# A change to a kernel

A Trainium2 kernel in raw Bass. Each change is traced through the code before it is run; then its result is given, and at the end why.

## The inputs

From the reference program:

~~~python
D_MODEL = 1024
BATCH = 1
SEQ = 1024
DEPTH = 2
DEC_BATCH = 8
DEC_SEQ = 8
PAST_LEN = 1024
PAGE_SIZE = 128
N_A_LAYERS = DEPTH // 2
N_B_LAYERS = DEPTH - N_A_LAYERS
N_HEADS = 16
HEAD_DIM = D_MODEL // N_HEADS
CONV_WIDTH = 3
D_FF = -(-8 * D_MODEL // (3 * 256)) * 256
PLE_DIM = 256
Q_BLOCK = 128
EPS = 1e-6
FORGET_BIAS_INIT = 3.0
kernel_name = "yoco_shortconv_forgetting_attn_step"
_drawn_inputs = setup_inputs
def setup_inputs(seed: int = 0) -> dict:
    key = jax.random.key(seed)
    ks = jax.random.split(key, 28)
    n_pages = PAST_LEN // PAGE_SIZE
    n_used = DEC_BATCH * n_pages
    n_pool = n_used + n_used // 4
    def nrm(k, shape, scale):
        return jax.random.normal(k, shape, jnp.float32) * scale
    return {
        'x_prompt': nrm(ks[0], (BATCH, SEQ, D_MODEL), 1.0),
        'x_sample': nrm(ks[1], (DEC_BATCH, DEC_SEQ, D_MODEL), 1.0),
        'state_conv': nrm(ks[2], (N_A_LAYERS, DEC_BATCH, CONV_WIDTH - 1, D_MODEL), 1.0),
        'cache_k': nrm(ks[3], (n_pool, PAGE_SIZE, N_HEADS, HEAD_DIM), 1.0),
        'cache_v': nrm(ks[4], (n_pool, PAGE_SIZE, N_HEADS, HEAD_DIM), 1.0),
        'cache_logf': jax.nn.log_sigmoid(FORGET_BIAS_INIT + nrm(ks[5], (n_pool, PAGE_SIZE, N_HEADS), 1.0)),
        'page_table': jax.random.permutation(ks[6], n_pool)[:n_used].reshape(DEC_BATCH, n_pages).astype(jnp.int32),
        'p_prompt': nrm(ks[7], (DEPTH, BATCH, SEQ, PLE_DIM), 1.0),
        'p_sample': nrm(ks[8], (DEPTH, DEC_BATCH, DEC_SEQ, PLE_DIM), 1.0),
        'norm_g': 1.0 + nrm(ks[9], (DEPTH, 4, D_MODEL), 0.02),
        'w_in': nrm(ks[10], (N_A_LAYERS, D_MODEL, 3 * D_MODEL), D_MODEL ** -0.5),
        'w_conv': nrm(ks[11], (N_A_LAYERS, CONV_WIDTH, D_MODEL), CONV_WIDTH ** -0.5),
        'w_out': nrm(ks[12], (N_A_LAYERS, D_MODEL, D_MODEL), D_MODEL ** -0.5),
        'g_kv': 1.0 + nrm(ks[13], (D_MODEL,), 0.02),
        'w_k': nrm(ks[14], (D_MODEL, D_MODEL), D_MODEL ** -0.5),
        'w_v': nrm(ks[15], (D_MODEL, D_MODEL), D_MODEL ** -0.5),
        'w_f': nrm(ks[16], (D_MODEL, N_HEADS), D_MODEL ** -0.5),
        'b_f': FORGET_BIAS_INIT + nrm(ks[17], (N_HEADS,), 0.1),
        'w_q': nrm(ks[18], (N_B_LAYERS, D_MODEL, D_MODEL), D_MODEL ** -0.5),
        'w_o': nrm(ks[19], (N_B_LAYERS, D_MODEL, D_MODEL), D_MODEL ** -0.5),
        'w_gate': nrm(ks[20], (DEPTH, D_MODEL, D_FF), D_MODEL ** -0.5),
        'w_up': nrm(ks[21], (DEPTH, D_MODEL, D_FF), D_MODEL ** -0.5),
        'w_down': nrm(ks[22], (DEPTH, D_FF, D_MODEL), D_FF ** -0.5),
        'w_ple': nrm(ks[23], (DEPTH, PLE_DIM, D_MODEL), PLE_DIM ** -0.5),
        'w_ple_gate': nrm(ks[24], (DEPTH, D_MODEL, D_MODEL), D_MODEL ** -0.5),
    }
def setup_inputs(seed=0):
    import zlib
    import numpy as np
    out = dict(_drawn_inputs(seed))
    spreads = {}
    factors = {'g_kv': 2.74}
    for name, (base, spread) in spreads.items():
        noise = np.random.default_rng([zlib.crc32(name.encode()), seed]).standard_normal(out[name].shape)
        drawn = base * np.exp(spread * noise) if base else spread * noise
        out[name] = __import__('jax').numpy.asarray(drawn.astype(out[name].dtype))
    for name, factor in factors.items():
        out[name] = (out[name] * factor).astype(out[name].dtype)
    return out
~~~

## The kernel

This version passes the check below. Parts that the changes do not touch are left out, as marked.

~~~python
from contextlib import ExitStack
import concourse.bass as bass
from concourse import mybir
F32 = mybir.dt.float32
F32R = mybir.dt.float32r
I32 = mybir.dt.int32
ALU = mybir.AluOpType
ACT = mybir.ActivationFunctionType
AX_X = mybir.AxisListType.X
ds = bass.ds
P = 128
D = 1024
C = D // P
SEQ = 1024
NB, NQ = 8, 8
NS = NB * NQ
T = SEQ + NS
H, DH = 16, 64
# ... lines 19 to 25 left out
NT = len(TILES)
TOKB = [(128 * i, 128) for i in range(8)] + [(SEQ, NS)]
NTB = len(TOKB)
# ... lines 29 to 31 left out
SLAB0, BLK0 = {}, {}
_s = _b = 0
for _name, _ns, _nb in STAGES:
    SLAB0[_name], BLK0[_name] = _s, _b
    _s, _b = _s + _ns, _b + _nb
SLABS, BLKS = _s, _b
RAWS = 2
HLS = 2
# ... lines 40 to 48 left out
ROW_G, ROW_KV, ROW_CONV, ROW_STATE, NVEC = 0, 8, 9, 12, 28
REG = C * T * 4
B0 = 16640
A_H, A_XH, A_XL, A_Y, A_G = (B0 + i * REG for i in range(5))
A_RAW = B0 + 5 * REG
A_WH = A_RAW + RAWS * 4096
A_WL = A_WH + HLS * 4096
A_STG = A_WL + HLS * 4096
A_MISC = A_STG + 8192
def trunk(nc, ins, outs):
# ... lines 59 to 63 left out
    kT_dram = nc.dram_tensor("kT_scratch", [D, T], F32).ap()
    fsum_dram = nc.dram_tensor("fsum_scratch", [2, H, SEQ], F32R).ap()
    def sb(name, shape, dt, off):
        return nc.alloc_sbuf_tensor_at(name, shape, dt, offset=off)
# ... lines 68 to 72 left out
    vT = sb("vT", [P, C, T], F32, A_Y)
    qo = sb("qo", [P, C, T], F32, A_G)
# ... lines 75 to 114 left out
    ident = misc("ident", [P, P])
# ... lines 116 to 124 left out
    lf = misc("lf", [P, NTB, H])
    bf = misc("bf", [H, 1])
    ptab = misc("ptab", [1, NB * NPG], I32)
    segm = misc("segm", [H, NS])
    one16 = misc("one16", [H, 1])
    fsum_new = misc("fsum_new", [H, NS])
    conv_rows = sb("conv_rows", [2 + 2 * NB, D], F32, A_STG)
    fz = sb("fz", [H, T], F32, A_G + 6 * T * 4)
    flog = sb("flog", [H, T], F32, A_G + 7 * T * 4)
    k_raw = sb("k_raw", [P, SEQ], F32, A_RAW + 4096)
    q_raw = sb("q_raw", [P, SEQ], F32, A_WH + 4096)
    k_hh = [sb(f"k_hh{i}", [P, SEQ], F32R, A_XH + 16384 * i) for i in range(2)]
# ... lines 137 to 153 stand in the diff
    sprob = sb("sprob", [P, NK + NS], F32, A_Y)
    o_rows = sb("o_rows", [P, 2 * P], F32, A_WL + 4096)
    sstat = sb("sstat", [P, 8], F32, A_Y + 4704)
    kpage = [sb(f"kpage{i}", [P, D], F32, A_Y + 4736 + 4096 * i) for i in range(4)]
    k_newT = sb("k_newT", [P, C, NS], F32, A_Y + 21120)
    lf_page = sb("lf_page", [P, NPG, H], F32, A_Y + 23168)
    nexpand = sb("nexpand", [H, P], F32, A_Y + 23680)
    qsel = sb("qsel", [NQ, P], F32, A_Y + 24192)
# ... lines 162 to 171 left out
    with ExitStack() as ctx:
        psum = ctx.enter_context(nc.psum_tensor("psum", [P, 8, 512], F32))
        def sem(name):
            return ctx.enter_context(nc.semaphore(name))
        def acc(b, t):
            return psum[:, 3 * (b % 2) + t, 0:TILES[t][1]]
        raw_landed = [sem(f"raw_landed{i}") for i in range(RAWS)]
        hi_ready = sem("hi_ready")
        lo_ready = sem("lo_ready")
        slab_used = sem("slab_used")
        acc_ready = sem("acc_ready")
        acc_free = sem("acc_free")
        consts = sem("consts")
# ... lines 185 to 189 left out
        rows_stored = [sem(f"rows_stored{i}") for i in range(2)]
# ... lines 191 to 207 left out
        kT_stored = sem("kT_stored")
        wf_landed, wf_hi_s, wf_lo_s = sem("wf_landed"), sem("wf_hi_s"), sem("wf_lo_s")
        f_acc, f_z = sem("f_acc"), sem("f_z")
        f_act, f_step = sem("f_act"), sem("f_step")
        f_stored = sem("f_stored")
        f_tr = sem("f_tr")
# ... lines 214 to 226 stand in the diff
        vpage_landed = [sem(f"vpage_landed{i}") for i in range(NPG)]
        lfpage_landed = sem("lfpage_landed")
        qbd_zero, qbd_ready = sem("qbd_zero"), sem("qbd_ready")
# ... lines 230 to 236 left out
        passed = sem("passed")
        block = ctx.enter_context(nc.Block())
        TR_X, TR_K, TR_V, TR_Y = 0, NTB, 2 * NTB, 3 * NTB
        ROWS0 = {TR_K: 0, TR_V: NTB - 8, TR_Y: NTB + 1}
        QBS = (7, 6, 1, 0, 5, 4, 3, 2)
        NI = len(QBS)
        NITEMS, NPAIRS = NI * H, NI * H // 2
        NG, HEADG = [], 0
# ... lines 245 to 254 left out
        def s_view(i):
            nk = (QBS[i % NI] + 1) * P
            b = S_AT[i % NI]
            return psum[:, b, 0:nk] if nk <= 512 else psum[:, b:b + 2, :].rearrange("p a b -> p (a b)")[:, 0:nk]
        def groups(i):
            nb = QBS[i % NI] + 1
            g = HEADG * (i // NI) + NG[i % NI]
# ... lines 262 to 271 stand in the diff
            if isinstance(b, int) and b == 0:
                return 13, 7, 6
            return b * 21 + 10, b * 11 + 5, b * 10 + 5
# ... lines 275 to 279 left out
        def _(sp):
            def cols(w, c0, n=P, k=C):
                return w[:, ds(c0, n)].rearrange("(k p) n -> p k n", p=P)
            def load(n, slot, src, k, width):
                if isinstance(n, int) and n < RAWS:
                    pass
                else:
                    sp.wait_ge(lo_ready, n + 1)
                sp.dma_start(raw[slot][:, :].rearrange("p (k n) -> p k n", k=k), src)\
                    .then_inc(raw_landed[slot], 16)
            def plain(name, w, skip=0, take=C):
                for m in range(skip, take):
                    load(SLAB0[name] + m, m % 2, cols(w, m * P), C, P)
# ... lines 293 to 317 left out
            def ple(layer):
                rows = w_ple[layer].rearrange("(k p) n -> p k n", p=P)
                for u in range(2):
                    load(SLAB0[f"pp{layer}"] + u, u, rows[:, :, u * 512:(u + 1) * 512], 2, 512)
                plain(f"pg{layer}", w_ple_gate[layer])
            ffn("ffn0", 0)
            ple(0)
            plain("k", w_k)
            plain("q", w_q[0])
            plain("v", w_v)
# ... lines 328 to 333 stand in the diff
                for pg in range(NPG):
                    sp.wait_ge(kpage_used, b * NPG + (pg + 1))
                    page = sp.value_load(ptab[0:1, ds(b * NPG + pg, 1)], min_val=0, max_val=POOL - 1)
                    sp.dma_start(kpage[pg % 4][:, :], k_pages[ds(page, 1)].rearrange("o t d -> (o t) d"))\
                        .then_inc(kpage_landed[pg % 4], 16)
            sp.wait_ge(so_taken, 4 * NB)
            plain("o", w_o[0], 1)
# ... lines 341 to 343 left out
        def _(pool):
            def mask(t, pattern, base, cm, op=ALU.is_ge, fill=MASKED):
                pool.affine_select(out=t, in_=t, compare_op=op, fill=fill, base=base, pattern=pattern,
                                   channel_multiplier=cm).then_inc(consts, 1)
            for tb, (t0, n) in enumerate(TOKB):
                dst = x_nat[:, tb, :] if tb < 8 else xs_nat[:, :]
                src = x_prompt[0, t0:t0 + n, :] if tb < 8 else x_sample.rearrange("b t d -> (b t) d")
                if tb == 3:
                    for r0, n_, s in ((ROW_G, 8, norm_g.rearrange("l k d -> (l k) d")),
# ... lines 353 to 355 left out
                        pool.dma_start(vec_nat[r0:r0 + n_, :], s).then_inc(vec_landed, 16)
                pool.dma_start(dst, src).then_inc(x_landed[tb], 16)
                if tb == 0:
                    pool.memset(ident[:, :], 0.0).then_inc(consts, 1)
                    pool.memset(ones[:, :], 1.0).then_inc(consts, 1)
                    pool.memset(eps_c[:, :], EPS).then_inc(consts, 1)
                    pool.wait_ge(consts, 3)
# ... lines 363 to 369 left out
            def ffn(layer, y_free):
                pool.wait_ge(rb_used, y_free)
                pool.memset(y[:, :, :], 0.0).then_inc(y_zero, 1)
                pool.wait_ge(acc_ready, NT * (BLK0[f"pp{layer}"] - C))
# ... lines 374 to 378 left out
            def store_rows(tr0, prompt, sample):
                for tb, (t0, n) in enumerate(TOKB):
# ... lines 381 to 384 left out
                    pool.dma_start(dst, rows_out[r % 2][0:n, :]).then_inc(rows_stored[r % 2], 16)
            pool.wait_ge(acc_free, ACCS + NT * (BLK0["k"] + 8))
            pool.dma_start(kT_dram.rearrange("(c p) t -> p c t", p=P), y[:, :, :]).then_inc(kT_stored, 16)
            pool.wait_ge(f_step, 2)
            pool.dma_start(logf_prompt[0].rearrange("(b p) h -> p b h", p=P), lf[:, 0:8, :])\
                .then_inc(f_stored, 16)
            pool.dma_start(logf_sample.rearrange("b t h -> (b t) h"), lf[P - NS:P, 8, :]).then_inc(f_stored, 16)
            store_rows(TR_K, k_prompt[0].rearrange("t h d -> t (h d)"), k_sample.rearrange("b t h d -> (b t) (h d)"))
            pool.wait_ge(wf_lo_s, 1)
            pool.memset(causal[:, :], 0.0).then_inc(consts, 1)
            pool.wait_ge(consts, 5)
            mask(causal[:, :], [[-1, P]], 0, 1)
            pool.wait_ge(f_step, 7)
# ... lines 398 to 437 stand in the diff
                if tb < 8:
                    pool.dma_start(v_prompt[0, t0:t0 + n].rearrange("t h d -> t (h d)"), v_keys[:, tb, :])\
                        .then_inc(v_stored, 16)
                else:
                    pool.dma_start(v_sample.rearrange("b t h d -> (b t) (h d)"), rows_out[NTB % 2][0:n, :])\
                        .then_inc(rows_stored[NTB % 2], 16)
            v_pages = cache_v.rearrange("n t h d -> n t (h d)")
            def load_lf(b):
                for pg in range(NPG):
                    page = pool.value_load(ptab[0:1, ds(b * NPG + pg, 1)], min_val=0, max_val=POOL - 1)
                    pool.dma_start(lf_page[:, pg, :], cache_logf[ds(page, 1)].rearrange("o t h -> (o t) h"))\
                        .then_inc(lfpage_landed, 16)
            def load_v(b):
                for pg in range(NPG):
                    pool.wait_ge(spv_done, b * (NPG + 1) + (pg + 1))
# ... lines 453 to 458 stand in the diff
            pool.wait_ge(consts, 9)
            mask(nexpand[:, :], [[1, H], [0, NQ]], 0, -1, ALU.not_equal, -1.0)
            mask(qsel[:, :], [[0, H], [1, NQ]], 0, -1, ALU.not_equal, 1.0)
            mask(wmask[:, :], [[1, 120]], -56, 0)
            pool.wait_ge(consts, 12)
            mask(wmask[:, :], [[-1, 120]], 56, 1)
            for r in range(2):
                pool.wait_ge(rows_stored[r], 16 * 5)
            for i in range(2):
                pool.memset(qdiag[i][:, :, :], 0.0).then_inc(qbd_zero, 1)
            pool.dma_start(k_newT[:, :, :], kT_dram[:, SEQ:T].rearrange("(c p) t -> p c t", p=P))\
                .then_inc(new_landed, 16)
# ... lines 471 to 483 stand in the diff
            with pool.Fori(0, NB - 1) as b:
                pool.wait_ge(cum_ready, b + 1)
                pool.sem_inc(passed, 1)
# ... lines 487 to 491 left out
            pool.wait_ge(rows_stored[0], 16 * (NTB + 1))
            pool.wait_ge(rows_stored[1], 16 * NTB)
# ... lines 494 to 496 left out
        def _(act_e):
            A = nc.scalar.activation
            def hi(n2, slot, gain=None):
                act_e.wait_ge(raw_landed[slot], n2 * 16 + 16)
                act_e.wait_ge(slab_used, n2 * 2 + (slot + 1))
                if gain is None:
                    A(w_hi[slot][:, :], raw[slot][:, :], ACT.Copy).then_inc(hi_ready, 1)
# ... lines 504 to 508 left out
            def hi_run(n, count, gain=None):
                for j in range(n, n + count):
                    hi(j // 2, j % 2, gain)
# ... lines 512 to 627 left out
            def ple(layer):
# ... lines 629 to 640 left out
                for m in range(C):
# ... lines 642 to 644 left out
                    for t, (t0, n) in enumerate(TILES):
                        q = (layer * C + m) * NT + t
                        act_e.wait_ge(acc_ready, NT * (b0 + 2 * m + 1) + t + 1)
                        if q >= NT:
                            act_e.wait_ge(ple_added, q + 1 - NT)
                        A(act[:, t0:t0 + n], acc(b0 + 2 * m + 1, t), ACT.Sigmoid).then_inc(ple_sig, 1)
# ... lines 651 to 664 left out
            hi_run(SLAB0["q"], 1, ROW_G + 4)
            act_e.wait_ge(f_z, NT)
            A(flog[:, :], fz[:, :], ACT.Abs).then_inc(f_act, 1)
            act_e.wait_ge(f_act, 1)
            A(flog[:, :], flog[:, :], ACT.Exp, scale=-1.0).then_inc(f_act, 1)
            act_e.wait_ge(f_act, 2)
            A(flog[:, :], flog[:, :], ACT.Ln, bias=ones[0:H, :]).then_inc(f_act, 1)
            for m in range(C):
# ... lines 673 to 698 stand in the diff
                        act_e.wait_ge(pt_ready, g + 1)
                        if i >= 4:
# ... lines 701 to 719 stand in the diff
                act_e.wait_ge(st_ready, count)
                A(kT[pg // 4][:, 0:4, (pg % 4) * P:(pg % 4 + 1) * P],
                  psum[:, 4, :].rearrange("p (c t) -> p c t", c=4), ACT.Copy).then_inc(st_act, 1)
            def sample_exps(b, par):
                act_e.wait_ge(ss_max, b + 1)
                A(sprob[:, 0:NK], psum[:, 2 * par:2 * par + 2, :].rearrange("p a b -> p (a b)"), ACT.Exp,
                  bias=sstat[:, 2:3], accum_out=sstat[:, 3:4]).then_inc(ss_exp, 1)
                A(sprob[:, NK:NK + NS], psum[:, 6, 0:NS], ACT.Exp,
                  bias=sstat[:, 2:3], accum_out=sstat[:, 4:5]).then_inc(ss_exp, 1)
            def sample_probT(b, count):
                act_e.wait_ge(spv_done, b * (NPG + 1) + NPG + 1)
                act_e.wait_ge(st_ready, count + 1)
                A(sprobT[:, 0:4, :], psum[:, 4, :].rearrange("p (c t) -> p c t", c=4), ACT.Copy).then_inc(st_act, 1)
                act_e.wait_ge(st_ready, count + 3)
                A(sprobT[0:NS, 8, :], psum[0:NS, 4, 0:P], ACT.Copy).then_inc(st_act, 1)
            def out_back(b):
                act_e.wait_ge(so_tr, b + 1)
                cols = ds(b * NQ + SEQ, NQ)
                for i in range(2):
                    A(qo_pairs(0, DH, i, cols), po_pairs(0, DH, i), ACT.Copy).then_inc(so_taken, 1)
            def next_in(b, count):
# ... lines 741 to 743 left out
                A(lf_pageT[:, 0:512], psum[0:H, 4, :], ACT.Copy).then_inc(st_act, 1)
# ... lines 745 to 782 left out
        def _(dve):
# ... lines 784 to 786 left out
            def lo(n2, slot, gain=None):
# ... lines 788 to 791 left out
                else:
                    for c in range(C):
                        part = slice(c * P, (c + 1) * P)
# ... lines 795 to 873 left out
            with dve.Fori(0, C // 2) as i:
                for u in range(2):
                    m = i * 2 + u
                    mm = ds(m, 1)
# ... lines 878 to 882 left out
                    def after(k):
# ... lines 884 to 935 left out
            def plain(name, dst, gain_next, scale=None, gain=None, squares=None, after=None, two=False):
                n0, b0 = SLAB0[name], BLK0[name]
                for m in range(C):
                    if two and m == 0:
                        pass
                    elif m < C - 1:
                        lo_run(n0 + m + 1, 1, gain)
                    elif gain_next != "none":
                        lo_run(n0 + m + 1, 1, gain_next)
                    for t, (t0, n) in enumerate(TILES):
                        tile_ready(b0 if two and m < 2 else b0 + m, t, t == NT - 1, two and m < 2,
                                   1 if two and m == 1 else 0)
                        if scale is None:
                            V.tensor_copy(dst[:, m, t0:t0 + n], acc(b0 + m, t)).then_inc(acc_free, 1)
                        else:
                            V.tensor_scalar(dst[:, m, t0:t0 + n], acc(b0 + m, t), scale, None, ALU.mult)\
                                .then_inc(acc_free, 1)
                    if squares and m > 1:
                        add_squares(squares, m - 1)
                    if after:
                        after(m)
                if squares:
                    add_squares(squares, C - 1)
# ... lines 959 to 1060 left out
            for t, (t0, n) in enumerate(TILES):
                dve.wait_ge(f_acc, t + 1)
                V.tensor_scalar(fz[:, t0:t0 + n], psum[0:H, 6 + t % 2, 0:n], bf[:, 0:1], None, ALU.add).then_inc(f_z, 1)
            dve.wait_ge(f_act, 3)
            V.scalar_tensor_tensor(flog[:, :], fz[:, :], 0.0, flog[:, :], ALU.min, ALU.subtract)\
                .then_inc(f_step, 1)
            def key_row(m):
                if m == 0:
                    dve.wait_ge(f_tr, 1)
                    V.tensor_copy(lf[:, :, :], psum[:, 6, 0:NTB * H].rearrange("p (b n) -> p b n", b=NTB))\
                        .then_inc(f_step, 1)
                row(TR_K, m, 7)
            plain("q", qo, ROW_KV, scale=SCALE, gain=ROW_G + 4, after=key_row)
            row(TR_K, 8, 7)
            V.memset(segm[:, :], 1.0).then_inc(f_step, 1)
            V.memset(one16[:, :], 1.0).then_inc(f_step, 1)
# ... lines 1077 to 1097 stand in the diff
                V.reduce_max(nmx[:, i % 4:i % 4 + 1], s_view(i), AX_X, negate=True).then_inc(s_max, 1)
            def take_probT(i):
                for g, kb, nb in groups(i):
                    if g % 2:
                        dve.wait_ge(pt_ready, g + 1)
                        if i >= 4:
# ... lines 1104 to 1133 stand in the diff
                dve.wait_ge(st_ready, count)
                dve.sem_inc(kpage_used, 1)
                V.tensor_copy(kT[pg // 4][:, 4:8, (pg % 4) * P:(pg % 4 + 1) * P],
                              psum[:, 5, :].rearrange("p (c t) -> p c t", c=4)).then_inc(st_dve, 1)
            def queries(b, par):
                cols = ds(b * NQ + SEQ, NQ)
                qd = qdiag[par][:, :, :].rearrange("p (j i) n -> p j i n", i=2)
                for i in range(2):
                    copy(qd[0:DH, :, i, 16 * i:16 * i + NQ], qo_pairs(0, DH, i, cols)).then_inc(qbd_ready, 1)
                    copy(qd[DH:P, :, i, 16 * i + NQ:16 * i + 2 * NQ], qo_pairs(DH, P, i, cols)).then_inc(qbd_ready, 1)
            def sample_max(b, par):
# ... lines 1145 to 1147 left out
                V.reduce_max(sstat[:, 1:2], psum[:, 6, 0:NS], AX_X, negate=True).then_inc(sp_step, 1)
                dve.wait_ge(sp_step, b * 4 + 2)
                V.tensor_tensor(sstat[:, 2:3], sstat[:, 0:1], sstat[:, 1:2], ALU.min).then_inc(ss_max, 1)
            def row_sums(b):
                dve.wait_ge(ss_exp, b * 2 + 4)
                V.tensor_tensor(sstat[:, 5:6], sstat[:, 3:4], sstat[:, 4:5], ALU.add).then_inc(sp_step, 1)
                dve.wait_ge(sp_step, b * 4 + 3)
                V.reciprocal(sstat[:, 6:7], sstat[:, 5:6]).then_inc(sp_step, 1)
            def sample_out(b, count):
# ... lines 1157 to 1160 left out
                V.tensor_scalar(o_rows[:, :], psum[:, 7, 0:2 * P], sstat[:, 6:7], None, ALU.mult).then_inc(so_rows, 1)
            def out_back(b):
                dve.wait_ge(so_tr, b + 1)
                cols = ds(b * NQ + SEQ, NQ)
                for i in range(2):
                    copy(qo_pairs(DH, P, i, cols), po_pairs(DH, P, i)).then_inc(so_taken, 1)
# ... lines 1167 to 1227 left out
        def _(pe):
            M = nc.tensor.matmul
# ... lines 1230 to 1233 left out
            def slab(n, slot):
                pe.wait_ge(lo_ready, n + (RAWS + 1))
            def tile_in_parts(blocks, xh, xl, xs0, t):
# ... lines 1237 to 1244 left out
                for out, slot in blocks:
# ... lines 1246 to 1248 left out
                    ins.then_inc(acc_ready, 1)
# ... lines 1250 to 1255 left out
            def block8(blk, par, slot, xh, xl, xs0=None):
                for t, (t0, n) in enumerate(TILES):
# ... lines 1258 to 1263 left out
                        ins = three(acc(par, t), w_hi[slot][:, k], w_lo[slot][:, k],
                                    xh[:, c, t0:t0 + n], xl[:, c, t0:t0 + n], c == 0, c == C - 1)
                    ins.then_inc(acc_ready, 1)
# ... lines 1267 to 1274 stand in the diff
                    for half in range(2):
                        for c in range(4):
                            ins = src_of(tb, t0, n, half, c, 2 * (g % 3) + half)
                        ins.then_inc(tr_ready, 1)
            def norm(name, seq):
                all_ones = ones[:, 0:1].broadcast_to([P, P])
                for k, (kind, t) in enumerate(seq):
# ... lines 1282 to 1286 left out
                    if kind == "post" or name == "n_kv":
                        pe.wait_ge(psq_added, 7 * PQ[name] + 7)
                        M(out, all_ones, SSUM[name][:, t0:t0 + n], start=True, stop=True).then_inc(post_sum, 1)
                        continue
                    for j in range(4):
# ... lines 1292 to 1294 left out
                        M(out, all_ones, sqp[q % 2][:, 1, 0:n], start=False, stop=j == 3).then_inc(sq_used, 1)
            pe.sem_inc(sq_used, 2)
            pe.wait_ge(consts, 4)
# ... lines 1298 to 1317 left out
            def plain(name, xh, xl, xs0=None, after=None, two=False, start=0):
                if two:
                    first_two(SLAB0[name], BLK0[name], xh, xl, xs0)
                for m in range(2 if two else start, C):
                    slab(SLAB0[name] + m, m % 2)
                    block8(BLK0[name] + m, m, m % 2, xh, xl, xs0)
                    if after:
                        after(m)
# ... lines 1326 to 1425 left out
            def key_row(tb):
                g, (t0, n) = TR_K + tb, TOKB[tb]
                if tb == 0:
                    pe.wait_ge(f_step, 1)
# ... lines 1430 to 1432 left out
                    ins.then_inc(f_tr, 1)
                    pe.wait_ge(f_step, 2)
# ... lines 1435 to 1438 left out
                        ins = out_of(y)(tb, t0, n, half, c, 6 + half)
                    ins.then_inc(tr_ready, 1)
            pe.wait_ge(acc_free, ACCS + NT * (BLK0["k"] + 8))
# ... lines 1442 to 1447 stand in the diff
                pe.wait_ge(tr_dve, TR_V)
                for tb in range(8):
                    ins = nc.tensor.transpose(psum[0:H, 6 + tb // 4, (tb % 4) * P:(tb % 4 + 1) * P], lf[:, tb, :],
                                              ident[:, :])
                    if tb % 4 == 3:
# ... lines 1453 to 1463 stand in the diff
                if i % NI == 0:
                    pe.wait_ge(aug_landed[hh], 32 * (g // 2 + 1))
                    pe.wait_ge(low_split, 2 * g + 2)
                if i >= S_BACK[i % NI]:
                    pe.wait_ge(exp_done, i - S_BACK[i % NI] + 1)
                qs = slice(qb * P, (qb + 1) * P)
                for part in range((qb + 4) // 4):
# ... lines 1471 to 1474 left out
                    M(out, q_hl[hh][:, qs], k_hh[hh][:, k0:k1], start=True, stop=False)
                    M(out, q_high[hh][:, qs], k_low[hh][:, k0:k1], start=False, stop=not diag)
                    if diag:
                        M(psum[:, b + part, k1 - k0 - P:k1 - k0], ident_r[:, :], causal_r[:, :], start=False,
                          stop=True).then_inc(s_ready, 1)
            def transpose_probs(i):
                pe.wait_ge(exp_done, i + 1)
# ... lines 1482 to 1509 stand in the diff
                if i + 2 < NITEMS:
                    scores(i + 2)
# ... lines 1512 to 1518 stand in the diff
            pe.wait_ge(pt_dve, HEADG * H // 2)
            pe.wait_ge(o_taken, NPAIRS)
            pe.wait_ge(consts, 13)
            pe.wait_ge(new_landed, 32)
            def page(b, pg, na, nv):
                pe.wait_ge(kpage_landed[pg % 4], b * 32 + 16 * (pg // 4 + 1))
                for half in range(2):
                    pe.wait_ge((st_act, st_dve)[half], (na, nv)[half] + 1)
                    for c in range(4):
                        f0 = (4 * half + c) * P
                        ins = nc.tensor.transpose(psum[:, 4 + half, c * P:(c + 1) * P], kpage[pg % 4][:, f0:f0 + P],
                                                  ident[:, :])
# ... lines 1531 to 1651 left out
    arrays, ins, outs = {}, [], []
# ... lines 1653 to 1661 left out
~~~

## The check

Each version is built for the chip and then run in the instruction-level simulator with its race detector on. The run must end, and the outputs must be finite and agree with the reference within bounds. A version can fail by a data race, a semaphore race, a deadlock, NaN or inf, wrong values, a read of memory that it has not written, or a refusal by the build. The simulator fills memory that was never written with NaN and refuses most reads of bytes that still belong to an earlier tile. The race detector takes semaphore waits and drains, with what follows from them, as order. Queue order serves between TensorE's matmuls and transposes, except in the row-tile case below; on another engine it does not order a compute instruction's write after an earlier compute instruction's read, whatever the distance. It also counts as data races, when nothing orders them, two engines on one PSUM bank and 32-partition quadrant, reads included; two matmuls from different row tiles of one tiling mode into one bank and quadrant; and two Pool instructions in which different Q7 cores both read or both write the same 16 partitions, the cores being counted from each operand's start partition. A wait on an engine's compute instruction covers its earlier compute instructions. Most reads of SBUF or PSUM bytes last written under another tensor's name are refused, padding included.

## Change 1, to the kernel above

~~~diff
--- before.py
+++ after.py
@@ -137,17 +137,17 @@
     k_low = [sb(f"k_low{i}", [DH + 4, SEQ], F32R, A_XH + 16384 * i + 4096) for i in range(2)]
     q_hl = [sb(f"q_hl{i}", [P, SEQ], F32R, A_XH + 16384 * i + 8192) for i in range(2)]
     q_high = [sb(f"q_high{i}", [DH + 4, SEQ], F32R, A_XH + 16384 * i + 12288) for i in range(2)]
-    fsum = sb("fsum", [H, SEQ], F32, A_XH + 16384)
-    fsum_hi = sb("fsum_hi", [H, SEQ], F32R, A_XH + 16384 + 8192)
-    fsum_lo = sb("fsum_lo", [H, SEQ], F32R, A_XH + 16384 + 4096)
+    fsum = sb("fsum", [H, SEQ], F32, A_STG)
+    fsum_hi = sb("fsum_hi", [H, SEQ], F32R, A_STG + 4096)
+    fsum_lo = sb("fsum_lo", [H, SEQ], F32R, A_STG)
     prob = [sb(f"prob{i}", [P, SEQ], F32, A_Y + 4736 + 4096 * i) for i in range(2)]
     probT = [sb(f"probT{i}", [P, 8, P], F32, off) for i, off in
              enumerate((A_Y, A_Y + 12928, A_Y + 17024, A_Y + 29792))]
     v_keys = sb("v_keys", [P, 8, D], F32, A_XL)
     nmx = sb("nmx", [P, 8], F32, A_Y + 4608)
-    rsum = sb("rsum", [P, 8], F32, A_Y + 4640)
-    rinv = sb("rinv", [P, 4, 1], F32, A_Y + 4672)
-    rinv_row = sb("rinv_row", [P, P], F32, A_Y + 4096)
+    rsum = sb("rsum", [P, 2 * 8], F32, A_Y + 4096)
+    rinv = sb("rinv", [P, 2 * 8, 1], F32, A_Y + 4160)
+    rinv_row = sb("rinv_row", [P, 512], F32, A_XL + 32768)
     NK = NPG * PAGE
     kT = [sb(f"kT{i}", [P, C, 512], F32, A_XH + 16384 * i) for i in range(2)]
     v_page = sb("v_page", [P, NPG, D], F32, A_XL)
@@ -214,13 +214,13 @@
         fs_stored = sem("fs_stored")
         v_stored = sem("v_stored")
         aug_one, mask_ready = sem("aug_one"), sem("mask_ready")
-        head_landed = sem("head_landed")
+        head_landed, head_raw_landed = sem("head_landed"), sem("head_raw_landed")
         aug_landed = [sem(f"aug_landed{i}") for i in range(2)]
         low_split = sem("low_split")
         s_ready, s_max, exp_done = sem("s_ready"), sem("s_max"), sem("exp_done")
         pt_ready, pt_act, pt_dve = sem("pt_ready"), sem("pt_act"), sem("pt_dve")
         pv_done, rinv_s, o_taken = sem("pv_done"), sem("rinv_s"), sem("o_taken")
-        rinv_row_ready = sem("rinv_row_ready")
+        rinv_spread, rinv_row_ready = sem("rinv_spread"), sem("rinv_row_ready")
         tab_landed = sem("tab_landed")
         new_landed = sem("new_landed")
         kpage_landed = [sem(f"kpage_landed{i}") for i in range(4)]
@@ -262,10 +262,8 @@
             return [(g, 0, nb)] if nb <= 4 else [(g, 0, 4), (g + 1, 4, nb - 4)]
         def groups_through(i):
             return groups(i)[-1][0] + 1
-        def o_view(u):
-            return psum[DH * u:DH * u + DH, 7, 0:P]
-        def rinv_view(u):
-            return psum[DH * u:DH * u + DH, 7, P:2 * P]
+        def o_view(u, qb):
+            return psum[DH * u:DH * u + DH, 7, P * (qb // 2):P * (qb // 2) + P]
         def ready(blk, t, two=False, second=0):
             return blk * NT + (2 * t + second + 1 if two else second * NT + t + 1)
         def st_before(b):
@@ -328,6 +326,14 @@
             plain("o", w_o[0], 0, 1)
             sp.dma_start(ptab[:, :], page_table.rearrange("(o b) n -> o (b n)", o=1)).then_inc(tab_landed, 16)
             sp.wait_ge(tab_landed, 16)
+            sp.wait_ge(acc_ready, NT * (BLK0["v"] + 8))
+            sp.wait_ge(kT_stored, 16)
+            for g in range(H):
+                hh, mm = g % 2, g // 2
+                if g:
+                    sp.wait_ge(low_split, 2 * g)
+                sp.dma_start(k_raw[0:DH, :], kT_dram[DH * g:DH * g + DH, 0:SEQ]).then_inc(head_raw_landed, 16)
+                sp.dma_start(q_raw[DH:P, :], qo[DH * hh:DH * hh + DH, mm, 0:SEQ]).then_inc(head_raw_landed, 16)
             sp.wait_ge(pv_done, NPAIRS)
             k_pages = cache_k.rearrange("n t h d -> n t (h d)")
             with sp.Fori(0, NB) as b:
@@ -398,40 +404,40 @@
             pool.dma_start(fsum_dram[0], fsum_hi[:, :]).then_inc(fs_stored, 16)
             pool.dma_start(fsum_dram[1], fsum_lo[:, :]).then_inc(fs_stored, 16)
             pool.wait_ge(kT_stored, 16)
-            pool.wait_ge(aug_one, 5)
-            def load_head(hp, hh):
-                keys = kT_dram[ds(hp * P + DH * hh, DH), 0:SEQ]
-                queries = qo[DH * hh:DH * hh + DH, ds(hp, 1), 0:SEQ].rearrange("p o t -> p (o t)")
-                pool.dma_start(k_raw[0:DH, :], keys).then_inc(head_landed, 16)
-                pool.dma_start(q_raw[DH:P, :], queries).then_inc(head_landed, 16)
+            pool.wait_ge(acc_ready, NT * (BLK0["v"] + 8))
+            def load_head(g):
+                hh, mm = g % 2, g // 2
+                keys = kT_dram[DH * g:DH * g + DH, 0:SEQ]
+                queries = qo[DH * hh:DH * hh + DH, mm, 0:SEQ]
+                if g > 1:
+                    pool.wait_ge(s_ready, NI * (g - 1))
                 for half in range(2):
                     part = slice(DH * half, DH * half + DH)
                     pool.dma_start(k_hh[hh][part, :], keys).then_inc(head_landed, 16)
                     pool.dma_start(q_hl[hh][part, :], queries).then_inc(head_landed, 16)
                 pool.dma_start(q_high[hh][0:DH, :], queries).then_inc(head_landed, 16)
-            def low_parts(hp, hh):
-                pool.wait_ge(head_landed, hp * 224 + 112 * (hh + 1))
-                pool.sem_inc(passed, 1)
+            def load_rows(g):
+                for t, r in ((k_low, DH), (q_high, DH + 2)):
+                    pool.dma_start(t[g % 2][r:r + 2, :], fsum_dram[:, g, :]).then_inc(aug_landed[g % 2], 16)
+            def low_parts(g):
+                hh = g % 2
+                pool.wait_ge(head_raw_landed, 32 * (g + 1))
+                pool.wait_ge(head_landed, 80 * (g + 1))
                 nc.gpsimd.tensor_tensor(k_low[hh][0:DH, :], k_raw[0:DH, :], k_hh[hh][0:DH, :].bitcast(F32), ALU.subtract)\
                     .then_inc(low_split, 1)
-                pool.wait_ge(low_split, hp * 4 + (2 * hh + 1))
-                pool.sem_inc(passed, 1)
+                pool.wait_ge(low_split, 2 * g + 1)
                 nc.gpsimd.tensor_tensor(q_hl[hh][DH:P, :], q_raw[DH:P, :], q_hl[hh][DH:P, :].bitcast(F32), ALU.subtract)\
                     .then_inc(low_split, 1)
-            def load_rows(hp, hh):
-                for t, r in ((k_low, DH), (q_high, DH + 2)):
-                    pool.dma_start(t[hh][r:r + 2, :], fsum_dram[:, ds(hp * 2 + hh, 1), :]
-                                   .rearrange("a o t -> a (o t)")).then_inc(aug_landed[hh], 16)
-            load_head(0, 0)
+                pool.wait_ge(low_split, 2 * g + 2)
+            load_head(0)
+            load_head(1)
+            pool.wait_ge(consts, 6)
+            pool.wait_ge(aug_one, 5)
             pool.wait_ge(fs_stored, 32)
-            load_rows(0, 0)
-            load_rows(0, 1)
-            pool.wait_ge(consts, 6)
-            low_parts(0, 0)
-            pool.wait_ge(low_split, 2)
-            load_head(0, 1)
-            low_parts(0, 1)
-            pool.wait_ge(low_split, 4)
+            load_rows(0)
+            load_rows(1)
+            low_parts(0)
+            low_parts(1)
             for tb, (t0, n) in enumerate(TOKB):
                 pool.wait_ge(tr_act, TR_V + tb + 1)
                 pool.wait_ge(tr_dve, TR_V + tb + 1)
@@ -453,6 +459,9 @@
                     page = pool.value_load(ptab[0:1, ds(b * NPG + pg, 1)], min_val=0, max_val=POOL - 1)
                     pool.dma_start(v_page[:, pg, :], v_pages[ds(page, 1)].rearrange("o t d -> (o t) d"))\
                         .then_inc(vpage_landed[pg], 16)
+            load_head(2)
+            load_rows(2)
+            low_parts(2)
             pool.memset(nexpand[:, :], 0.0).then_inc(consts, 1)
             pool.memset(qsel[:, :], 0.0).then_inc(consts, 1)
             pool.memset(wmask[:, :], 0.0).then_inc(consts, 1)
@@ -471,13 +480,11 @@
             pool.dma_start(v_new[:, :], v_sample.rearrange("b t h d -> (b t) (h d)")).then_inc(new_landed, 16)
             pool.wait_ge(tab_landed, 16)
             load_lf(0)
-            with pool.Fori(1, H // 2) as hp:
-                for hh in range(2):
-                    pool.wait_ge(low_split, hp * 4 + 2 * hh)
-                    pool.wait_ge(s_ready, hp * 16 + (8 * hh - 8))
-                    load_head(hp, hh)
-                    load_rows(hp, hh)
-                    low_parts(hp, hh)
+            pool.wait_ge(qbd_zero, 2)
+            for g in range(3, H):
+                load_head(g)
+                load_rows(g)
+                low_parts(g)
             pool.wait_ge(pv_done, NPAIRS)
             pool.wait_ge(pt_ready, HEADG * H)
             pool.wait_ge(v_stored, 16 * 8)
@@ -673,26 +680,30 @@
                 hi_run(SLAB0["q"] + m + 1, 1, ROW_G + 4 if m < C - 1 else ROW_KV)
                 row(TR_K, m, 6)
             row(TR_K, 8, 6)
-            hi_run(SLAB0["v"] + 1, 7, ROW_KV)
+            hi_run(SLAB0["v"] + 1, 3, ROW_KV)
+            act_e.wait_ge(f_step, 6)
+            act_e.wait_ge(rows_stored[1], 16 * 4)
+            A(fsum_hi[:, :], fsum[:, :], ACT.Copy).then_inc(f_act, 1)
+            hi_run(SLAB0["v"] + 4, 4, ROW_KV)
             hi_run(SLAB0["o"], 1)
             act_e.wait_ge(acc_free, ACCS + NT * (BLK0["v"] + 8))
             act_e.wait_ge(aug_one, 1)
             for hh in range(2):
                 A(k_low[hh][DH:DH + 4, :], k_raw[DH:DH + 4, :], ACT.Copy).then_inc(aug_one, 1)
                 A(q_high[hh][DH:DH + 4, :], k_raw[DH:DH + 4, :], ACT.Copy, scale=-1.0).then_inc(aug_one, 1)
-            act_e.wait_ge(f_step, 6)
-            A(fsum_hi[:, :], fsum[:, :], ACT.Copy).then_inc(f_act, 1)
             act_e.wait_ge(consts, 6)
             A(causal_r[:, :], causal[:, :], ACT.Copy).then_inc(mask_ready, 1)
             A(ident_r[:, :], ident[:, :], ACT.Copy).then_inc(mask_ready, 1)
             for tb in range(NTB):
+                if tb == 8:
+                    act_e.wait_ge(fs_stored, 32)
                 row(TR_V, tb)
             def exps(i):
                 act_e.wait_ge(s_max, i + 1)
                 if i >= 2:
                     act_e.wait_ge(pt_ready, groups_through(i - 2))
                 A(prob[i % 2][:, 0:(QBS[i % NI] + 1) * P], s_view(i), ACT.Exp, bias=nmx[:, i % 4:i % 4 + 1],
-                  accum_out=rsum[:, i % 4:i % 4 + 1]).then_inc(exp_done, 1)
+                  accum_out=rsum[:, i % 16:i % 16 + 1]).then_inc(exp_done, 1)
             def take_probT(i):
                 for g, kb, nb in groups(i):
                     if g % 2 == 0:
@@ -701,19 +712,19 @@
                             act_e.wait_ge(pv_done, i // 2 - 1)
                         A(probT[i % 4][:, kb:kb + nb, :], psum[:, 5, 0:nb * P].rearrange("p (c t) -> p c t", c=nb),
                           ACT.Copy).then_inc(pt_act, 1)
-            def take_rinv(p):
-                act_e.wait_ge(pv_done, p + 1)
-                if p:
-                    act_e.wait_ge(o_taken, p)
-                A(rinv_row[:, :], psum[:, 7, P:2 * P], ACT.Copy).then_inc(rinv_row_ready, 1)
+            def take_rinv(g):
+                act_e.wait_ge(rinv_spread, g + 1)
+                if g:
+                    act_e.wait_ge(o_taken, g)
+                A(rinv_row[:, :], psum[:, 5, :], ACT.Copy).then_inc(rinv_row_ready, 1)
             exps(0)
             for i in range(NITEMS):
                 if i + 1 < NITEMS:
                     exps(i + 1)
                 take_probT(i)
-                if i % 2 and i > 1:
-                    take_rinv(i // 2 - 1)
-            take_rinv(NPAIRS - 1)
+                if i % NI == 0 and i:
+                    take_rinv(i // NI - 1)
+            take_rinv(H - 1)
             act_e.sem_inc(st_act, 1 + 2)
             act_e.sem_inc(ss_exp, 2)
             def page_half(pg, count):
@@ -1077,21 +1088,28 @@
             dve.wait_ge(f_step, 4)
             V.memset(segm[:, :].rearrange("p (b t) -> p b t", b=NB)[:, :, 0:1], 0.0).then_inc(f_step, 1)
             dve.wait_ge(kT_stored, 16)
-            plain("v", vT, None, gain=ROW_KV)
-            dve.wait_ge(f_tr, 3)
-            dve.wait_ge(f_step, 5)
-            V.tensor_tensor_scan(fsum[:, :], one16[:, :].broadcast_to([H, SEQ]),
-                                 psum[0:H, 6:8, :].rearrange("p a b -> p (a b)"), 0.0,
-                                 ALU.mult, ALU.add).then_inc(f_step, 1)
-            dve.wait_ge(f_step, 6)
-            V.memset(k_raw[DH:DH + 4, :], 1.0).then_inc(aug_one, 1)
-            dve.wait_ge(f_act, 4)
-            V.tensor_tensor(fsum_lo[:, :], fsum[:, :], fsum_hi[:, :].bitcast(F32), ALU.subtract)\
-                .then_inc(f_step, 1)
-            dve.wait_ge(f_tr, 4)
-            V.tensor_tensor_scan(fsum_new[:, :], segm[:, :], psum[0:H, 5, P - NS:P], 0.0, ALU.mult, ALU.add)\
-                .then_inc(f_step, 1)
+            def forget_sums(m):
+                if m == 1:
+                    dve.wait_ge(f_tr, 3)
+                    dve.wait_ge(f_step, 5)
+                    dve.wait_ge(rows_stored[0], 16 * 5)
+                    V.tensor_tensor_scan(fsum[:, :], one16[:, :].broadcast_to([H, SEQ]),
+                                         psum[0:H, 6:8, :].rearrange("p a b -> p (a b)"), 0.0,
+                                         ALU.mult, ALU.add).then_inc(f_step, 1)
+                elif m == 4:
+                    dve.wait_ge(f_act, 4)
+                    V.tensor_tensor(fsum_lo[:, :], fsum[:, :], fsum_hi[:, :].bitcast(F32), ALU.subtract)\
+                        .then_inc(f_step, 1)
+                    dve.wait_ge(f_tr, 4)
+                    V.tensor_tensor_scan(fsum_new[:, :], segm[:, :], psum[0:H, 6, P - NS:P], 0.0, ALU.mult, ALU.add)\
+                        .then_inc(f_step, 1)
+                elif m == 6:
+                    dve.wait_ge(lo_ready, RAWS + SLAB0["v"] + 8)
+                    V.memset(k_raw[DH:DH + 4, :], 1.0).then_inc(aug_one, 1)
+            plain("v", vT, None, gain=ROW_KV, after=forget_sums)
             for tb in range(NTB):
+                if tb == 8:
+                    dve.wait_ge(fs_stored, 32)
                 row(TR_V, tb)
             def maxes(i):
                 dve.wait_ge(s_ready, i + 1)
@@ -1104,30 +1122,30 @@
                             dve.wait_ge(pv_done, i // 2 - 1)
                         V.tensor_copy(probT[i % 4][:, kb:kb + nb, :],
                                       psum[:, 6, 0:nb * P].rearrange("p (c t) -> p c t", c=nb)).then_inc(pt_dve, 1)
-            def inverse(p):
-                dve.wait_ge(exp_done, 2 * p + 2)
-                c = 2 * (p % 2)
-                V.reciprocal(rinv[:, c:c + 2, 0], rsum[:, c:c + 2]).then_inc(rinv_s, 1)
-            def normed(p):
-                dve.wait_ge(rinv_row_ready, p + 1)
-                head = 2 * p // NI
-                r0 = DH * (head % 2)
+            def inverse(g):
+                dve.wait_ge(exp_done, NI * (g + 1))
+                c = NI * (g % 2)
+                V.reciprocal(rinv[:, c:c + NI, 0], rsum[:, c:c + NI]).then_inc(rinv_s, 1)
+            def normed(g):
+                dve.wait_ge(pv_done, NI // 2 * (g + 1))
+                dve.wait_ge(rinv_row_ready, g + 1)
+                r0 = DH * (g % 2)
                 for u in range(2):
-                    qb = QBS[(2 * p + u) % NI]
-                    ins = V.tensor_tensor(qo[r0:r0 + DH, head // 2, qb * P:qb * P + P], o_view(u),
-                                          rinv_row[DH * u:DH * u + DH, :], ALU.mult)
+                    ins = V.tensor_tensor(qo[r0:r0 + DH, g // 2, 0:SEQ].rearrange("p (j i n) -> p j i n", j=4, i=2)[:, :, 1 - u, :],
+                                          psum[DH * u:DH * u + DH, 7, :].rearrange("p (j n) -> p j n", j=4),
+                                          rinv_row[DH * u:DH * u + DH, :].rearrange("p (j n) -> p j n", j=4), ALU.mult)
                 ins.then_inc(o_taken, 1)
             maxes(0)
             maxes(1)
             for i in range(NITEMS):
                 if i + 2 < NITEMS:
                     maxes(i + 2)
+                if i % NI == 1 and i > 1:
+                    normed(i // NI - 1)
                 take_probT(i)
-                if i % 2 and i > 1:
-                    normed(i // 2 - 1)
-                if i % 2:
-                    inverse(i // 2)
-            normed(NPAIRS - 1)
+                if i % NI == NI - 1:
+                    inverse(i // NI)
+            normed(H - 1)
             dve.sem_inc(st_dve, 1 + 1)
             dve.sem_inc(kpage_used, 4)
             def page_half(pg, count):
@@ -1267,8 +1285,6 @@
             def transposes_in(tr0, src_of):
                 for tb, (t0, n) in enumerate(TOKB):
                     g = tr0 + tb
-                    if g == TR_V + 2:
-                        pe.wait_ge(f_step, 8)
                     if g >= 3:
                         pe.wait_ge(tr_act, g - 2)
                         pe.wait_ge(tr_dve, g - 2)
@@ -1442,6 +1458,9 @@
             plain("q", xs_hi, xs_lo, after=key_row)
             key_row(8)
             def forget_rows(m):
+                if m == 3:
+                    pe.wait_ge(f_step, 6)
+                    nc.tensor.transpose(psum[0:H, 6, 0:P], lf[:, 8, :], ident[:, :]).then_inc(f_tr, 1)
                 if m:
                     return
                 pe.wait_ge(tr_act, TR_V)
@@ -1453,11 +1472,11 @@
                         ins.then_inc(f_tr, 1)
             plain("v", xs_hi, xs_lo, after=forget_rows)
             pe.wait_ge(acc_free, ACCS + NT * (BLK0["v"] + 8))
-            nc.tensor.transpose(psum[0:H, 5, 0:P], lf[:, 8, :], ident[:, :]).then_inc(f_tr, 1)
             transposes_in(TR_V, out_of(vT))
             pe.wait_ge(tr_act, TR_Y)
             pe.wait_ge(tr_dve, TR_Y)
             pe.wait_ge(mask_ready, 2)
+            pe.wait_ge(f_step, 8)
             def scores(i):
                 g, qb = i // NI, QBS[i % NI]
                 hh, b = g % 2, S_AT[i % NI]
@@ -1482,28 +1501,35 @@
                 for g, kb, nb in groups(i):
                     if g >= 2:
                         pe.wait_ge((pt_act, pt_dve)[g % 2], g // 2)
+                    if i % NI == 1 and i > 1 and g % 2 == 0:
+                        pe.wait_ge(rinv_row_ready, i // NI)
                     for c in range(nb):
                         ins = nc.tensor.transpose(psum[:, 5 + g % 2, c * P:(c + 1) * P],
                                                   prob[i % 2][:, (kb + c) * P:(kb + c + 1) * P], ident[:, :])
                     ins.then_inc(pt_ready, 1)
             def outputs(p):
                 head = 2 * p // NI
-                if p >= 1:
-                    pe.wait_ge(o_taken, p)
+                if p % (NI // 2) == 0 and p:
+                    pe.wait_ge(o_taken, head)
                 through = groups_through(2 * p + 1)
                 pe.wait_ge(pt_act, (through + 1) // 2)
                 pe.wait_ge(pt_dve, through // 2)
-                nb = [QBS[(2 * p + u) % NI] + 1 for u in range(2)]
-                for c in range(nb[0]):
+                qb = [QBS[(2 * p + u) % NI] for u in range(2)]
+                for c in range(qb[0] + 1):
                     for u in range(2):
-                        if c < nb[u]:
-                            M(o_view(u), v_keys[:, c, DH * head:DH * head + DH], probT[(2 * p + u) % 4][:, c, :],
-                              start=c == 0, stop=c == nb[u] - 1)
-                pe.wait_ge(rinv_s, p + 1)
-                for u in range(2):
-                    ins = M(rinv_view(u), rinv[:, 2 * (p % 2) + u, :].broadcast_to([P, DH]), ident[:, :],
-                            start=True, stop=True)
+                        if c <= qb[u]:
+                            ins = M(o_view(u, qb[u]), v_keys[:, c, DH * head:DH * head + DH], probT[(2 * p + u) % 4][:, c, :],
+                                    start=c == 0, stop=c == qb[u])
                 ins.then_inc(pv_done, 1)
+            def spread(g):
+                pe.wait_ge(rinv_s, g + 1)
+                pe.wait_ge(pt_act, HEADG // 2 * (g + 1) + (1 if g < H - 1 else 0))
+                for k in range(0, NI, 2):
+                    for u in range(2):
+                        qb = QBS[k + u]
+                        ins = M(psum[DH * u:DH * u + DH, 5, P * (qb // 2):P * (qb // 2) + P],
+                                rinv[:, NI * (g % 2) + k + u, :].broadcast_to([P, DH]), ident[:, :], start=True, stop=True)
+                ins.then_inc(rinv_spread, 1)
             scores(0)
             scores(1)
             for i in range(NITEMS):
@@ -1512,7 +1538,10 @@
                 transpose_probs(i)
                 if i % 2 == 0 and i:
                     outputs(i // 2 - 1)
+                if i % NI == 0 and i:
+                    spread(i // NI - 1)
             outputs(NPAIRS - 1)
+            spread(H - 1)
             pe.sem_inc(st_ready, 3)
             pe.sem_inc(spv_done, NPG + 1)
             pe.wait_ge(pt_act, HEADG * H // 2)
~~~

### Trace

1. The diff, hunk by hunk.
 - fsum, fsum_hi and fsum_lo move to A_STG; rsum and rinv grow to 16 columns; rinv_row becomes [P, 512] at A_XL + 32768.
 - Semaphores head_raw_landed and rinv_spread are added. `o_view` gains a column block by qb in bank 7, and rinv_view goes.
 - SP gains the k_raw/q_raw loads for 16 heads.
 - Pool: load_head has five DMAs per head, heads 0 and 1 are loaded ahead, head 2 moves up, and the loop is unrolled over 3..15.
 - ACT: fsum_hi is made inside the v slabs, row 8 waits on fs_stored, and take_rinv runs per head from bank 5.
 - DVE: forget_sums runs inside plain("v"), and inverse and normed run per head.
 - PE: the lf[:, 8] transpose goes to bank 6 after m == 3, spread goes to bank 5, and outputs loses its rinv matmuls.

2. Do the new fsum addresses collide with stored rows? A_STG spans 8192 bytes. The rows alternate by `rows_out[r % 2]`, presumably at A_STG and A_STG + 4096 (those declarations are left out). TR_K uses r = 0..8, so slot 0 stores five rows and slot 1 four. DVE waits `rows_stored[0], 16 * 5` before the scan, and ACT waits `rows_stored[1], 16 * 4` before fsum_hi. V's row 8 has r = 9, slot 1, and both writers wait `fs_stored, 32`. fsum_lo overwrites fsum in place, element on element, and is later read only under its own name. The space is covered.

3. Can the reordered forget chain deadlock? f_step counts are 1 flog, 2 lf, 3 and 4 memsets, 5 segm zeros, 6 scan, 7 fsum_lo, 8 fsum_new. ACT gives hi for v+1..v+3, then waits f_step 6. DVE reaches the scan after m = 1, having needed hi only up to v+2. At m = 3 DVE needs v+4, which ACT gives after fsum_hi. At m = 4 DVE waits f_act 4 (fsum_hi) and f_tr 4. PE issues f_tr 4 after block m = 3, behind f_step 6, so bank 6 is no longer being scanned. acc uses banks 0 to 5 only. The chain advances, and the f_step 8 wait before scores protects bank 6 afterwards.

4. Are k_raw and q_raw free when SP writes them? `sp.wait_ge(acc_ready, NT * (BLK0["v"] + 8))` follows the last v matmul, which waited on lo_ready of slab v+7. Slot 1 of raw and of w_hi is therefore finished with; slab o+0 uses slot 0. DVE's memset of k_raw[64:68] has its own lo_ready wait and touches other partitions than the SP load. Both loads are F32 to F32, so the casting restriction on HWDGE is not touched. For g = 1 SP waits low_split 2, for g = 15 it waits 30: both subtracts of the previous head are complete. head_raw_landed has one pair in flight at a time, and 32, 64, ..., 512 are exact totals.

5. Now head_landed. load_head(g) issues k_hh and q_hl for two halves (4 DMAs) and q_high (1), each `.then_inc(head_landed, 16)`: 80 per head. low_parts(g) waits `head_landed, 80 * (g + 1)`. The opening order is `load_head(0)`, `load_head(1)`, waits on consts 6, aug_one 5 and fs_stored 32, load_rows(0), load_rows(1), `low_parts(0)`. The `if g > 1` guard gives load_head(1) no wait at all.

6. Can the wait at 80 be met by head 1's increments? Ten DMAs, 160 counts in all, may be in flight on one semaphore. Each DMA posts 16 increments from engines that finish independently. For example, 70 counts from head 0 and 10 from head 1 reach 80 while part of k_hh[0] or q_hl[0] is not yet written. The Trainium skill on DMA describes this case: two DMAs in flight on one semaphore let the later one's engine completions fill the earlier one's count, and issue on one queue does not order completion.

7. Does anything between close it? consts 6 is Pool's own mask, aug_one 5 is ACT and DVE, and fs_stored 32 counts the fsum stores issued before. None waits on a head_landed DMA. head_raw_landed 32 is SP's pair. The removed code held `pool.wait_ge(low_split, 2)` between the first head's subtracts and the second load_head; that wait went with the hunk. The suspicion stands: the wait at 80 can be met by different increments. The first low-part subtract then reads k_hh[0] without order, the second q_hl[0].

8. Later heads: low_parts(1) waits 160, the full total. load_head(2) comes after it and after s_ready 8, and heads 3..15 are serial. The defect is confined to the first pair. aug_landed is per hh, with load_rows(2) behind head 0's scores, so those counts are clean.

9. Bank 5 sharing: the group counts per head are 2,2,1,1,2,2,1,1 = 12. spread(0) at i = 8 waits pt_act 7, covering group 12. The next even group, 14 at i = 9, waits rinv_row_ready 1. ACT copies bank 5 in take_rinv(0) after take_probT(8). No two engines meet in bank 5.

10. Bank 7: the pairs (7,6), (1,0), (5,4), (3,2) put odd qb at u = 0 and columns qb // 2. Each start clears bits of the whole bank in its own two quadrants, but the earlier pair's sums are already finished, so nothing is lost. normed's `1 - u` maps u = 0 to odd blocks. outputs at i = 10 waits o_taken 1, which DVE gives at i = 9 from pv_done 4 and rinv_row_ready 1. No cycle.

11. Layout: rsum at 4096..4159 and rinv at 4160..4223 sit between probT[0] and nmx at 4608. rinv_row ends at A_XL + 34816, exactly REG. Nothing overlaps.

12. Weighing: the only fault found is the head_landed wait at 80 with 160 counts outstanding. It is present in the program order on every schedule, since both loads are always issued before that wait. An unordered read of k_hh[0] is its consequence, but the ambiguous wait comes first. The forecast is a semaphore race.

Verdict before the run: it fails with a semaphore race (chance of passing: 6 in 100).

### Result

The version failed with a semaphore race.

~~~text
SemaphoreRace: Pool (I-908) waits for semaphore $168 head_landed >= 80, which can be met by Pool (I-889) (incremented it to 16), Pool (I-890) (incremented it to 32), Pool (I-891) (incremented it to 48), Pool (I-892) (incremented it to 64), Pool (I-893) (incremented it to 80) and also by Pool (I-894) (incremented it to 96), Pool (I-895) (incremented it to 112), Pool (I-896) (incremented it to 128), Pool (I-897) (incremented it to 144), Pool (I-898) (incremented it to 160): on hardware the wait may pass after either.
~~~

## Trying a fix

Step 6 found it: I-889 to I-893 are head 0's loads, I-894 to I-898 head 1's. Waiting for 160 before either head's subtracts preserves the prefetch. A separate count slip: `normed` now gives `o_taken` H increments, yet PE still awaits `NPAIRS`, 64 against 16.

~~~diff
--- before.py
+++ after.py
@@ -423,5 +423,5 @@
                 hh = g % 2
                 pool.wait_ge(head_raw_landed, 32 * (g + 1))
-                pool.wait_ge(head_landed, 80 * (g + 1))
+                pool.wait_ge(head_landed, 80 * max(g + 1, 2))
                 nc.gpsimd.tensor_tensor(k_low[hh][0:DH, :], k_raw[0:DH, :], k_hh[hh][0:DH, :].bitcast(F32), ALU.subtract)\
                     .then_inc(low_split, 1)
@@ -1547,5 +1547,5 @@
             pe.wait_ge(pt_act, HEADG * H // 2)
             pe.wait_ge(pt_dve, HEADG * H // 2)
-            pe.wait_ge(o_taken, NPAIRS)
+            pe.wait_ge(o_taken, H)
             pe.wait_ge(consts, 13)
             pe.wait_ge(new_landed, 32)
~~~

At 160 all ten opening loads must have landed, and `load_head(2)` comes later in Pool's order, so no other increment can meet the wait. Later heads keep exact totals. Sixteen calls of `normed` now meet PE's wait, which would otherwise deadlock, and the last one still protects bank 7. The remaining risk is a left-out wait with an old per-pair count, or another hidden fault in the reused space; a pass is more likely than not. Chance of passing: 74 in 100.

The patched version passed the check.

The run confirms both edits together; neither was tested alone, and the patched version was not run on a chip. `max(g + 1, 2)` cures the race in the simulator but adds more order than needed: `low_parts(0)` now waits for head 1's five loads as well, so their overlap with head 0's subtracts is given up. One `head_landed` semaphore per `hh` would keep that overlap. The early loads remain.

## Why change 1 failed

An increment that a wait did not count is safe when it is ordered after the wait, or after the increments that the wait counted. The second head's loads were ordered after neither. The Trainium skill's DMA page gives the reason: with two DMAs in flight on one semaphore, the later one's engine completions can fill the earlier one's count, observed on trn2 as stale reads.

In the kernel before the change, `low_parts(0, 0)` and `pool.wait_ge(low_split, 2)` stood before `load_head(0, 1)`, so one head's loads were in flight at a time. The values on a chip could be wrong: the subtracts could read `k_hh[0]` or `q_hl[0]` before the loads land (not run).

The second rule concerns `o_taken`: a wait for more than all the increments a program makes can never pass. Moving the increment from each pair to each head lowered the total, and the unchanged wait in PE's tail had to follow.

The trace in hindsight. Steps 5 to 7 decided it, and they hold: 80 counts per head, ten DMAs outstanding, and the removed `low_split` wait.

The trace missed a second fault. PE's tail kept `pe.wait_ge(o_taken, NPAIRS)`, a hang behind the reported race by the printed counts, though no run showed it alone. Step 10 follows `o_taken` only as far as its first count, and step 12's "the only fault found" stops short of the tail. The patched version waits for `H`.

Step 2's `rows_out` addresses rest on left-out declarations. Step 11's "Nothing overlaps" is false of the addresses: `sprob` starts at `A_Y` and takes 4352 bytes per partition, so it covers `rsum` and `rinv`. They share the bytes safely only because `sprob` is used later, in the sample part; the simulator raised no objection to the shared bytes or to step 2's addresses.

To carry over. When a change issues a second group of DMAs before the first group's wait, check that the wait's count cannot be filled by the second group on the same semaphore. When a change alters how often a semaphore is incremented, as here from per pair to per head, recount every wait on that semaphore, including those in unchanged lines.
